# A change to a kernel

A Trainium2 kernel in raw Bass. Each change is traced through the code before it is run; then its result is given, and at the end why.

## The inputs

From the reference program:

~~~python
D_MODEL = 1024
BATCH = 1
SEQ = 1024
DEPTH = 2
N_MIXERS = 2
RMS_EPS = 1e-6
ROPE_THETA = 10000.0
Q_BLOCK = 128
MAX_POS_OFFSET = 4096
DA_HEADS = 8
DA_QK_DIM = 64
DA_V_DIM = 2 * DA_QK_DIM
DA_WIDTH = DA_HEADS * DA_V_DIM
MLA_HEADS = 8
MLA_Q_LORA = 384
MLA_KV_LORA = 256
MLA_NOPE = 128
MLA_ROPE = 64
MLA_V = 128
MLA_WIDTH = MLA_HEADS * MLA_V
MLA_IN = MLA_Q_LORA + MLA_KV_LORA + MLA_ROPE + MLA_WIDTH
DEPTH_2 = 1
HEAD_DIM = 64
A_GROUPS = 4
A_WIDTH = A_GROUPS * HEAD_DIM
CHUNK = 128
B_HEADS = 6
B_WIDTH = B_HEADS * HEAD_DIM
DIL_PAIRS = ((128, 1), (512, 4), (2048, 16))
C_HEADS_PER_GROUP = 2
C_GROUPS = len(DIL_PAIRS)
C_HEADS = C_GROUPS * C_HEADS_PER_GROUP
C_WIDTH = C_HEADS * HEAD_DIM
C_DILATIONS = tuple(d for (w, d) in DIL_PAIRS for _ in range(C_HEADS_PER_GROUP))
N_OFFSETS = DIL_PAIRS[0][0] // DIL_PAIRS[0][1] + 1
MIX_WIDTH = A_WIDTH + B_WIDTH + C_WIDTH
IN_WIDTH = 2 * A_WIDTH + 3 * B_WIDTH + 3 * C_WIDTH
D_FF = 2816
CONV_WIDTH = 3
EPS = 1e-6
def setup_inputs(seed=0):
    out = dict(first_inputs(seed))
    for name, value in second_inputs(seed + 1).items():
        if name != "x":
            out[name + "_2"] = value
    return out
def setup_inputs(seed=0):
    import zlib
    import numpy as np
    out = dict(_drawn_inputs(seed))
    spreads = {}
    factors = {'norm_g0': 5.215,
     'lam_q1': 125.824,
     'lam_k1': 64.0,
     'lam_q2': 8.0,
     'lam_k2': 8.0,
     'subln_g': 5.964,
     'ada_b1': 4.129,
     'norm_g1': 8.0,
     'q_a_norm_g': 8.0,
     'kv_a_norm_g': 8.0,
     'g_sgu_2': 5.542,
     'conv_b_2': 4.265,
     'b_sp_2': 2.851}
    for name, (base, spread) in spreads.items():
        noise = np.random.default_rng([zlib.crc32(name.encode()), seed]).standard_normal(out[name].shape)
        drawn = base * np.exp(spread * noise) if base else spread * noise
        out[name] = __import__('jax').numpy.asarray(drawn.astype(out[name].dtype))
    for name, factor in factors.items():
        out[name] = (out[name] * factor).astype(out[name].dtype)
    return out
~~~

## The kernel

This version passes the check below. Parts that the changes do not touch are left out, as marked.

~~~python
import math
from contextlib import ExitStack
import numpy as np
import concourse.bass as bass
from concourse import mybir
F32 = mybir.dt.float32
F32R = mybir.dt.float32r
I32 = mybir.dt.int32
ALU = mybir.AluOpType
ACT = mybir.ActivationFunctionType
AX = mybir.AxisListType
P = 128
S = 1024
D = 1024
NT = D // P
HALF = 512
EPS = 1e-6
HEADS = 8
KVEC = 3
# ... lines 20 to 23 left out
def vector_pieces():
    at, pieces, column = 0, [], {}
    for name, rows in VECTORS:
        column[name] = at
# ... lines 28 to 43 left out
    before = (127 - c < r).astype(np.float32)
# ... lines 45 to 55 left out
def _build(nc, A, out, consts, ctx):
    def sem(name):
        return ctx.enter_context(nc.semaphore(name))
    def wait(e, s, value):
        if isinstance(value, int) and value <= 0:
            return
        e.wait_ge(s, value)
# ... lines 63 to 78 left out
    def view(at, *dims):
        n = math.prod(dims)
        first, area = next((f, t) for f, end, t in areas if f <= at and at + n <= end)
        v = area[:, at - first:at - first + n]
        if len(dims) == 2:
            v = v.rearrange("p (a b) -> p a b", a=dims[0])
        elif len(dims) == 3:
            v = v.rearrange("p (a b c) -> p a b c", a=dims[0], b=dims[1])
        return v
# ... lines 88 to 90 left out
    XT = view(xt_at, NT, S)
    h_at = take(2 * NT * S)
    HH, HL = rounded("h_high", h_at, NT, S), rounded("h_low", h_at + NT * S, NT, S)
    Hact = view(h_at + NT * S, NT, S)
    g_at = take(NT * S)
    G = view(g_at, NT, S)
# ... lines 97 to 108 left out
    ones = view(take(P), P)
    pieces, column, nvec = vector_pieces()
    VC = view(take(KVEC * P), KVEC * P)
    mod = view(take(96), 96)
    small = view(take(64), 64)
    eps_c, one_c, zero_c = small[:, 0:1], small[:, 1:2], small[:, 2:3]
# ... lines 115 to 124 left out
    blocks, before, neg_before, causal = (masks[:, i * P:(i + 1) * P] for i in range(4))
# ... lines 126 to 134 left out
    class Region:
        def __init__(self, *pieces):
            self.pieces = [list(p) for p in (pieces or (TAIL,))]
# ... lines 138 to 150 left out
    PS = ctx.enter_context(nc.psum_tensor("PS", [P, 8, HALF], F32))
    def banks(b, n=1):
        return PS[:, b:b + n, :].rearrange("p b c -> p (b c)")
    def col(name, i=0, n=1):
        return VC[:, column[name] + i:column[name] + i + n]
# ... lines 156 to 158 left out
    in_ld = [sem(f"in_ld{i}") for i in range(14)]
# ... lines 160 to 167 left out
    SQA, SQ, RR = (view(sc_at + i * S, S) for i in (5, 6, 7))
    diag_r = NB[0]
    SQA2, SQ2, R12 = (view(sc_at + i * S, S) for i in (2, 3, 4))
    ang, tn, tr = (view(sc_at + i * S, S) for i in (2, 3, 4))
# ... lines 172 to 176 left out
    rstd_tok = small[:, 32:40]
# ... lines 178 to 356 left out
    def exp_and_log(e):
        e.preload_act_table_set("natural_log_exp_and_others")
    def scalar_setup(e):
        exp_and_log(e)
        for t in range(NT):
# ... lines 362 to 368 left out
            if t == 4:
                e.wait_ge(s["vt_tr"], 1)
                e.activation(VC[:, 0:nvec], banks(6)[:, 0:nvec], ACT.Copy).then_inc(s["vt_ev"], 1)
                e.drain()
                e.activation(silu_c, VC[:, 0:16], ACT.Exp, scale=-1.0).then_inc(s["silu"], 1)
        e.drain()
        e.wait_ge(s["rope"], 1)
        e.activation(rstd_tok, rstd_tok, ACT.Ln, bias=eps_c, scale=1.0 / D)
        e.drain()
        e.activation(rstd_tok, rstd_tok, ACT.Exp, scale=-0.5).then_inc(s["rstd0"], 1)
        e.wait_ge(s["lam"], 1)
        e.activation(lam_s[:, 0:1], lam_s[:, 0:1], ACT.Exp).then_inc(s["lam"], 1)
        e.activation(lam_s[:, 1:2], lam_s[:, 1:2], ACT.Exp).then_inc(s["lam"], 1)
# ... lines 382 to 385 left out
    def mod_products(e, m, c_at, ks=range(NT)):
        for k in ks:
            c = silu_c[:, c_at + k:c_at + k + 1]
            if k == 0:
                e.wait_ge(in_ld[9], 16 * m - 160)
# ... lines 391 to 407 left out
    def split_high(e, src, w, arrived, freed):
        e.wait_ge(*arrived)
        if freed is not None:
            wait(e, *freed)
        e.activation(w[0][:, :, :], src, ACT.Copy).then_inc(s["ws_high"], 1)
    def split_low(e, src, w, n):
        e.wait_ge(s["ws_high"], n + 1)
        e.tensor_tensor(w[1][:, :, :], src, w[0][:, :, :].bitcast(F32), ALU.subtract).then_inc(s["ws_low"], 1)
    norm_sems = [sem("norm_" + n) for n in ("sumsq", "rstd", "scaled", "ready", "high")]
    norm_total = dict(ss=0, rr=0, hn=0, hs=0, nh=0)
    def norm_base(**more):
        base = dict(norm_total)
        for name, n in more.items():
            norm_total[name] += n
        return [base[n] for n in ("ss", "rr", "hn", "hs", "nh")]
    def norm(ready, region, width, tiles, src, dst, gain, shift, sqa, bk):
        ss, rr, hn, hs, nh = norm_sems
        bs, br, bn, b, bh = norm_base(ss=sqa is not None, rr=1, hn=tiles * (shift is not None), hs=tiles,
                                      nh=tiles * (dst is None))
        def tensor(e):
            e.wait_ge(*ready)
            for h in range(2):
                last = e.matmul(banks(bk + h), ones, sqa[:, h * HALF:(h + 1) * HALF], start=True, stop=True)
            last.then_inc(ss, 1)
        def scalar(e, scalar_after=None):
            if sqa is not None:
                e.wait_ge(ss, bs + 1)
                e.activation(region, banks(bk, 2), ACT.Ln, bias=eps_c, scale=1.0 / width)
                e.drain()
                e.activation(region, region, ACT.Exp, scale=-0.5).then_inc(rr, 1)
            if shift is not None:
                for t in range(tiles):
                    if scalar_after is not None and t == 1:
                        scalar_after(e)
                    e.wait_ge(hn, bn + t + 1)
                    if dst is not None:
                        e.activation(dst(t), dst(t), ACT.Identity, bias=shift(t)).then_inc(hs, 1)
                    else:
                        e.activation(HH[:, t, :], NB[t % 2], ACT.Identity, bias=shift(t)).then_inc(nh, 1)
        def vector(e, after_tile=None, before_four=None):
            e.wait_ge(rr, br + 1)
# ... lines 449 to 453 left out
            for t in range(tiles):
# ... lines 455 to 464 left out
                e.scalar_tensor_tensor(NB[t % 2], src(t), gain(t), region, ALU.mult, ALU.mult).then_inc(hn, 1)
# ... lines 466 to 471 left out
        return dict(tensor=tensor, scalar=scalar, vector=vector, ready=(hs, b))
# ... lines 473 to 477 left out
    def keep_x(e, turn, ready):
        e.wait_ge(*ready)
        e.dma_start(x_kept.rearrange("t p n -> p t n"), XT[:, :, :]).then_inc(s["x_kept"], 16)
        if turn:
            e.wait_ge(*norm3.first_rstd)
            e.dma_start(r_kept, RR).then_inc(s["x_kept"], 16)
    def fetch_x(e, turn, free):
# ... lines 485 to 487 left out
        e.dma_start(XT[:, :, :], x_kept.rearrange("t p n -> p t n")).then_inc(s["x_back"], 16)
        if turn:
            e.dma_start(RR, r_kept).then_inc(s["x_back"], 16)
    op_sems = [sem("op_" + n) for n in ("done", "out", "sq", "sq_used", "g_high", "g_low")]
    op_count = [0, 0, 0]
    norm_mid = sem("norm_mid")
    class OutProj:
        def __init__(self, weight, row0, kt, gate_at, squares, raw_free, split_free, src_ready, x_back, g2, early=0, early_ready=(),
                     final=None, rescale=False):
            self.final, self.rescale = final, rescale
            self.kt, self.gate_at, self.squares = kt, gate_at, squares
            self.raw_free, self.split_free, self.src_ready, self.x_back, self.g2 = raw_free, split_free, src_ready, x_back, g2
            self.early, self.early_ready = early, early_ready
            self.w = A[weight][row0:row0 + kt * P, :].rearrange("(t p) n -> p t n", p=P)
            self.full, self.fb = slot_full, arrivals(4, 4)
            self.tile = new_tiles(8)
            (self.done, self.ev, self.sq, self.squ, self.gh, self.gl) = op_sems
            self.b, self.bs, self.bg = op_count
            op_count[0] += 1
            op_count[1] += bool(squares)
            op_count[2] += kt if g2 is H2 else 0
            self.finished = (self.done, 16 * self.b + 16)
            self.squared = (self.squ, 9 * self.bs + 8)
# ... lines 511 to 514 left out
        def sync(self, e, between=None):
            for j in range(2):
                wait(e, s["ws_low"], self.tile - 1 + j)
                for sm, v in self.raw_free:
                    wait(e, sm, v)
                e.dma_start(self.raw(j), self.w[:, :, j * P:(j + 1) * P]).then_inc(self.full[j], 16)
            if between is not None:
                between(e)
            with e.Fori(0, 3) as it:
                for j in range(2):
                    e.wait_ge(s["ws_low"], 2 * it + (self.tile + j + 1))
                    e.dma_start(self.raw(j), self.w[:, :, bass.ds(2 * P * it + (2 + j) * P, P)]).then_inc(self.full[j], 16)
        def parts(self, j):
            return tuple(x[:, 0:self.kt, :] for x in split[j])
        def first_pe(self, e):
            for sm, v in self.early_ready:
                wait(e, sm, v)
            for ks in (range(self.early), range(self.early, self.kt)):
                if ks[0]:
                    for sm, v in self.src_ready:
                        wait(e, sm, v)
                for j in range(2):
                    if not ks[0]:
                        e.wait_ge(s["ws_low"], self.tile + j + 1)
                        e.wait_ge(self.ev, 9 * self.b + 1 + j)
# ... lines 540 to 552 left out
        def tile_pe(self, e, n, j, first=False):
            e.wait_ge(s["ws_low"], n + (self.tile + 1))
            e.wait_ge(self.ev, n + (9 * self.b + 1))
# ... lines 556 to 562 left out
        def tensor(self, e):
            if self.early:
                self.first_pe(e)
            else:
                for sm, v in self.src_ready:
                    wait(e, sm, v)
                self.tile_pe(e, 0, 0, True)
                self.tile_pe(e, 1, 1)
            with e.Fori(1, 3) as it:
                for j in range(2):
                    self.tile_pe(e, 2 * it + j, j)
            self.tile_pe(e, 6, 0)
            if self.halves is None:
                self.tile_pe(e, 7, 1)
            else:
                self.last_pe(e)
        def last_pe(self, e):
            e.wait_ge(s["ws_low"], 7 + (self.tile + 1))
            e.wait_ge(self.ev, 7 + (9 * self.b + 1))
            for h in range(2):
# ... lines 583 to 592 stand in the diff
        def tile_act(self, e, n, j, more):
            if self.squares:
                e.wait_ge(self.ev, n + (9 * self.b + 3))
                last = e.activation(SQ, sq_of(XT[:, bass.ds(n, 1), :]), ACT.Square)
                if self.final is not None:
                    last = e.activation(SQ2, sq_of(XT[:, bass.ds(n, 1), :]), ACT.Square,
                                        scale=VC[:, bass.ds(n + column[self.final], 1)])
                last.then_inc(self.sq, 1)
            if more:
                self.high(e, n + 2, j)
        def first_high(self, e, j):
            for sm, v in self.split_free:
                wait(e, sm, v)
# ... lines 606 to 608 left out
        def scalar(self, e):
            for j in range(2):
                if not self.early:
                    self.first_high(e, j)
                if j == 0 and self.g2 is H2:
                    for sm, v in self.src_ready:
                        wait(e, sm, v)
                    for k in range(self.early, self.kt):
                        self.g_high(e, k)
            with e.Fori(0, 3) as it:
                for j in range(2):
                    self.tile_act(e, 2 * it + j, j, True)
            self.tile_act(e, 6, 0, False)
            if self.halves is None:
                self.tile_act(e, 7, 1, False)
        def tile_scale(self, e, n):
            if self.rescale:
                x = sq_of(XT[:, bass.ds(n, 1), :])
                e.scalar_tensor_tensor(x, x, VC[:, bass.ds(n + column["final_norm_g"], 1)], RR, ALU.mult, ALU.mult)
                e.drain()
        def tile_dve(self, e, n, j, more):
            self.tile_scale(e, n)
            for h in range(2):
                e.wait_ge(self.done, 2 * n + (16 * self.b + h + 1))
                x = sq_of(XT[:, bass.ds(n, 1), h * HALF:(h + 1) * HALF])
                last = e.scalar_tensor_tensor(x, banks(2 * j + h), mod[:, bass.ds(n + self.gate_at, 1)], x,
                                              ALU.mult, ALU.add)
            last.then_inc(self.ev, 1)
            if more:
                split_low(e, self.raw(j), self.parts(j), n + (self.tile + 2))
            if self.squares:
                e.wait_ge(self.sq, n + (9 * self.bs + 1))
                last = e.tensor_tensor(SQA, SQA, SQ, ALU.add)
                if self.final is not None:
# ... lines 643 to 648 stand in the diff
            if self.squares:
                e.drain()
                e.memset(SQA, 0.0)
                if self.final is not None:
                    e.memset(SQA2, 0.0)
                e.drain()
            for j in range(2):
                if not self.early:
                    self.first_low(e, j)
                if j == 0 and self.g2 is H2:
                    for k in range(self.early, self.kt):
# ... lines 660 to 668 stand in the diff
                e.sem_inc(self.ev, 1)
    class NormHalves:
        def __init__(self, out, bank_at, gain, shift):
# ... lines 672 to 677 stand in the diff
            self.region = R12 if self.fused else RR
            self.ready = (self.hs, self.bhs)
            self.first_rstd = (self.rr, self.brr + n - 1)
            self.x_final = (out.ev, 9 * out.b + 11)
        def cols(self, h):
            return slice(h * HALF, (h + 1) * HALF)
        def stat_pe(self, e, h):
            o = self.out
            if h == 0:
                e.wait_ge(o.ev, 9 * o.b + 9)
            e.wait_ge(o.squ, 9 * o.bs + 8 + h)
            n = 1 + self.fused
            for i, x in enumerate((SQA, SQA2)[0:n]):
                last = e.matmul(banks(self.bank_at + n * h + i), ones, x[:, self.cols(h)], start=True, stop=True)
            last.then_inc(self.ss, 1)
        def square(self, e, h):
            o, c = self.out, self.cols(h)
            e.wait_ge(o.ev, 9 * o.b + 10 + h)
            last = e.activation(SQ[:, c], XT[:, 7, c], ACT.Square)
            if self.fused:
                last = e.activation(SQ2[:, c], XT[:, 7, c], ACT.Square, scale=col(o.final, 7))
            last.then_inc(o.sq, 1)
        def rstd(self, e, h):
            c, n = self.cols(h), 1 + self.fused
            e.wait_ge(self.ss, self.bss + h + 1)
            e.activation(RR[:, c], banks(self.bank_at + n * h), ACT.Ln, bias=eps_c, scale=1.0 / D)
            e.drain()
            e.activation(RR[:, c], RR[:, c], ACT.Exp, scale=-0.5).then_inc(self.rr, 1)
        def second_rstd(self, e, h):
            c = self.cols(h)
            e.wait_ge(norm_mid, h + 1)
            e.activation(R12[:, c], R12[:, c], ACT.Ln, bias=eps_c, scale=1.0 / D)
            e.drain()
            e.activation(R12[:, c], R12[:, c], ACT.Exp, scale=-0.5).then_inc(self.rr, 1)
        def high(self, e, h, t):
            i, c = NT * h + t, self.cols(h)
            e.wait_ge(self.hn, self.bhn + i + 1)
            e.activation(HH[:, t, c], NB[t % 2][:, c], ACT.Identity, bias=self.shift(t)).then_inc(self.nh, 1)
        def scalar(self, e):
            self.square(e, 0)
            self.rstd(e, 0)
            self.square(e, 1)
            if self.fused:
                self.second_rstd(e, 0)
            for t in range(NT):
                self.high(e, 0, t)
                if t == 3:
                    self.rstd(e, 1)
                if t == 5 and self.fused:
                    self.second_rstd(e, 1)
            for t in range(NT):
                self.high(e, 1, t)
        def evacuate(self, e, h):
            o, c = self.out, self.cols(h)
            e.wait_ge(o.done, 16 * o.b + 15 + h)
            e.scalar_tensor_tensor(XT[:, 7, c], banks(2 + h), mod[:, 7 + o.gate_at:8 + o.gate_at], XT[:, 7, c],
                                   ALU.mult, ALU.add).then_inc(o.ev, 1)
        def add(self, e, h):
            o, c = self.out, self.cols(h)
            e.wait_ge(o.sq, 9 * o.bs + 8 + h)
            last = e.tensor_tensor(SQA[:, c], SQA[:, c], SQ[:, c], ALU.add)
            if self.fused:
                last = e.tensor_tensor(SQA2[:, c], SQA2[:, c], SQ2[:, c], ALU.add)
            last.then_inc(o.squ, 1)
        def middle(self, e, h):
            c = self.cols(h)
            e.wait_ge(self.rr, self.brr + 2 * h + 1)
            e.tensor_tensor(R12[:, c], banks(self.bank_at + 2 * h + 1), RR[:, c], ALU.mult)
            e.drain()
            e.tensor_tensor(R12[:, c], R12[:, c], RR[:, c], ALU.mult).then_inc(norm_mid, 1)
        def both(self, e, h):
            c = self.cols(h)
            e.wait_ge(self.rr, self.brr + 2 * h + 2)
# ... lines 751 to 763 left out
        def vector(self, e):
# ... lines 765 to 773 left out
            else:
                e.wait_ge(self.rr, self.brr + 1)
# ... lines 776 to 785 left out
            else:
                e.wait_ge(self.rr, self.brr + 2)
# ... lines 788 to 791 left out
    slot_full = [sem(f"slot_full{i}") for i in range(4)]
# ... lines 793 to 798 left out
    def sq_of(x):
        return x.rearrange("p a b -> p (a b)")
    next_split = (rounded("next_high", g_at + 4 * S, NT, P), rounded("next_low", g_at + 5 * S, NT, P))
    def pe_two_tiles(e, halves, bk, done):
        for h in range(2):
            for k in range(NT):
                e.wait_ge(halves.ready[0], halves.ready[1] + NT * h + k + 1)
# ... lines 806 to 812 left out
    def mod_pe(e, m, bk, acc=None, n=3):
# ... lines 814 to 819 left out
    def mod_out(e, m, first, bias, bk, n=3):
        e.wait_ge(s["md_pe"], m + 2)
        e.tensor_tensor(mod[:, bass.ds(first, n)], banks(bk)[:, 0:n],
                        VC[:, bass.ds(bias, n)], ALU.add).then_inc(s["md_out"], 1)
    def diff_attention():
        R = Region((xt_at, NT * S), TAIL)
# ... lines 826 to 829 left out
        QN, KN, VR = (R(S) for _ in range(3))
# ... lines 831 to 834 left out
        SQt, RR, OS = R(HALF), R(HALF), R(HALF)
# ... lines 836 to 838 left out
        pj, pjA = sem("da_proj_done"), sem("da_proj_read")
        swp, swf, zs = sem("da_swapped"), sem("da_swap_used"), sem("da_z_silu")
        qkr, qkh, kcp = sem("da_qk_ready"), sem("da_qk_high"), sem("da_k_copied")
        sc, mx, ex, pr = sem("da_scores"), sem("da_max"), sem("da_exp"), sem("da_probs")
        tr = [sem("da_tr0"), sem("da_tr1")]
        te = [sem("da_tr_out_dve"), sem("da_tr_out_act")]
        pv, osd, ss, ln, rr, gt = (sem("da_" + n) for n in ("pv", "o_copied", "o_sumsq", "o_ln", "o_rstd", "o_gated"))
        mod_ld, mod_used = in_ld[5], sem("da_mod_used")
# ... lines 847 to 849 left out
        SCALE = 64 ** -0.5
        PJ = 4
        COLUMNS = [3 * D // P, 0, D // P, 2 * D // P]
        Q, V_AT = 2, 6
# ... lines 854 to 860 left out
        def load_mod(e, h, part):
            ks = MOD_PARTS[part]
            wait(e, mod_used, 3 * h + part)
            w = A["ada_w1"].rearrange("(t p) n -> p t n", p=P)
            e.dma_start(mod_stage[:, 0:len(ks), :], w[:, ks[0]:ks[-1] + 1, bass.ds(MCH * h, MCH)]).then_inc(mod_ld, 16)
        def sync(e):
# ... lines 867 to 893 left out
            e.wait_ge(pj, 8 * HEADS)
            e.dma_start(gate_b, w_cols("ada_w0", 2 * D + HALF, HALF)).then_inc(gate_ld[1], 16)
# ... lines 896 to 910 left out
        def pe_first(e):
            e.wait_ge(s["ws_low"], base + 2)
            for k in range(NT):
                e.wait_ge(n0_ready[0], n0_ready[1] + k + 1)
                for c in range(4):
                    last = mm3(e, banks(c), split[c // 2], k, H2, slice((c % 2) * HALF, (c % 2 + 1) * HALF),
                               k == 0, k == NT - 1)
                    if k == NT - 1:
                        last.then_inc(pj, 1)
                if k == 1:
                    shift_columns(e, 1)
            for c in range(4, 8):
# ... lines 923 to 926 left out
                last.then_inc(pj, 1)
# ... lines 928 to 930 left out
        def pe_chunk(e, hh, c):
# ... lines 932 to 937 left out
            last.then_inc(pj, 1)
        def turn_index(h, q):
            return 9 * h + (q if q == 0 else q + 1)
        def pe_v(e, hh):
            e.wait_ge(pjA, 8 * hh + 8)
            for g in range(2):
# ... lines 944 to 947 left out
                last.then_inc(tr[g], 1)
        def pe_scores(e, h, q):
# ... lines 950 to 952 left out
            wait(e, ex, 8 * h + q)
# ... lines 954 to 1008 left out
        def tensor(e):
            pe_first(e)
            pe_head(e, 0, None, 1)
            with e.Fori(1, HEADS - 1) as it:
                pe_head(e, it, it - 1, it + 1)
            pe_head(e, HEADS - 1, HEADS - 2, None)
            pe_trans(e, HEADS - 1, 7)
            mod_pe(e, HEADS + 3, PJ, gate_b[:, 0, :], 4)
            pe_pv(e, HEADS - 1, 3)
            pe_sumsq(e, HEADS - 1, 1)
# ... lines 1019 to 1051 left out
        def halves(c):
# ... lines 1053 to 1139 left out
        def dve_rope(e, hh, c):
            n = c % 2
            hs = slice(n * HALF, (n + 1) * HALF)
            dst = (QN if c < Q + 2 else KN)[:, hs]
# ... lines 1144 to 1266 left out
        return dict(sync=sync, tensor=tensor, scalar=scalar, vector=vector, pj=pj, gated=(gt, 17),
                    first_high=first_high, first_low=first_low, scored=(sc, 8 * HEADS), probs_read=(tr[1], 9 * HEADS))
    RANKQ, RANKC = 3, 2
# ... lines 1270 to 1272 left out
    QA, CK = RT(RANKQ, S), RT(RANKC, S)
# ... lines 1274 to 1279 left out
    def latent_input(slots_free, halves):
# ... lines 1281 to 1284 left out
        pj, ev, swp = sem("li_proj"), sem("li_out"), sem("li_swapped")
        squ, ss, rr, kd, kh = (sem("li_" + n) for n in ("sq_used", "sumsq", "rstd", "k_rope", "k_high"))
        ready = sem("li_ready")
        dst = [QA[:, i, :] for i in range(RANKQ)] + [CK[:, i, :] for i in range(RANKC)]
# ... lines 1289 to 1294 left out
        def sync(e):
            for i in range(TILES):
                wait(e, s["ws_low"], base - 1 + i)
                load(e, i)
# ... lines 1299 to 1351 left out
        def scalar(e):
            for i in range(TILES):
# ... lines 1354 to 1356 left out
                bk = 2 * (i % 3)
# ... lines 1358 to 1378 left out
        def vector(e):
# ... lines 1380 to 1382 left out
            for i in range(TILES):
# ... lines 1384 to 1390 left out
                elif i == KP:
                    bk = 2 * (i % 3)
# ... lines 1393 to 1407 left out
        return dict(sync=sync, tensor=tensor, scalar=scalar, vector=vector, pj=(pj, TILES), ready=ready,
                    read=(ev, KP + HEADS),
                    lows=base + TILES, first_high=first_high, first_low=first_low)
    class Head:
        def __init__(self, h, half, odd):
            self.h, self.half, self.odd = h, half, odd
            self.sets = 6 * h + 2 * half + 6
            self.lows = 4 * h + 2 * half + 6
            self.turn = 2 * odd
        def next(self):
            return Head(self.h + 1, self.half + self.odd, 1 - self.odd)
    def latent_attention(li):
        R = Region((h_at + NT * MCH, 2 * NT * S - NT * MCH), tuple(RT.pieces[0]))
        X = Region((raw_at, 2 * NT * P + 64), (split_at, 4 * NT * P))
        QNH, QNL, KNH, KNL = ([rounded(f"{name}{i}", R.at(S), S) for i in range(2)]
# ... lines 1423 to 1433 left out
        pj, qh, low, rlA = sem("la_proj"), sem("la_high"), sem("la_low"), sem("la_v_read")
        qs = sem("la_rope_high")
        sc, mx, ex, pr = sem("la_scores"), sem("la_max"), sem("la_exp"), sem("la_probs")
        tr, te = sem("la_tr"), sem("la_tr_out")
        pv, gt = sem("la_pv"), sem("la_gated")
        SCALE = (P + ROPE_W) ** -0.5
        SET = 4
        MOD_AT = {0: range(0, 3), 1: range(3, 6), 2: range(6, 8), 4: range(0, 2), 5: range(2, 6), 6: range(6, 8)}
        INIT = {"R0": 0, "R1": 1, "Q0": 2, "Q1": 3, "K0": 5, "K1": 6}
# ... lines 1443 to 1574 left out
        def tensor(e):
            e.wait_ge(li["ready"], 1)
            e.wait_ge(*li["read"])
            t0 = Head(0, 0, 0)
            for name in INIT:
                pe_set(e, t0, name, True)
            pe_scores(e, t0, 0)
            pe_head(e, t0, None)
            with e.Fori(0, 3) as it:
                pe_head(e, Head(2 * it + 1, it, 1), Head(2 * it, it, 0))
                pe_head(e, Head(2 * it + 2, it + 1, 0), Head(2 * it + 1, it, 1))
            pe_head(e, Head(7, 3, 1), Head(6, 3, 0), False)
            pe_pv(e, Head(7, 3, 1), 3)
# ... lines 1588 to 1592 left out
        def act_set(e, t, name, init=False):
            n = t if init or name[0] == "V" else t.next()
            x = int(name[1])
            src = banks(INIT[name] if init else SET)
# ... lines 1597 to 1607 left out
            else:
                dst = (QNH if name[0] == "Q" else KNH)[n.odd]
# ... lines 1610 to 1637 left out
        def scalar(e):
            t0 = Head(0, 0, 0)
            for name in INIT:
                act_set(e, t0, name, True)
                if name == "R1":
                    act_rope(e, t0, 0, 2)
            act_exp(e, t0, 0)
            act_head(e, t0)
            with e.Fori(0, 3) as it:
                act_head(e, Head(2 * it + 1, it, 1))
                act_head(e, Head(2 * it + 2, it + 1, 0))
            act_head(e, Head(7, 3, 1), False)
        def dve_set(e, t, name, init=False):
# ... lines 1651 to 1654 left out
            src = banks(INIT[name] if init else SET)
# ... lines 1656 to 1725 left out
        return dict(sync=sync, tensor=tensor, scalar=scalar, vector=vector, pj=(pj, 56), gated=(gt, 17))
    A_W = 256
    B_AT, C_AT, QKV = 2 * A_W, 2 * A_W + 3 * 384, 384
    def spatial_gating(slots_free, halves):
        R = Region(*MIXING)
# ... lines 1731 to 1735 left out
        pj, act, ss, rr, vn, wm = (sem("sg_" + n) for n in ("proj", "act", "sumsq", "rstd", "v_normed", "w_masked"))
# ... lines 1737 to 1744 left out
        def sync(e):
            load(e, 2)
            load(e, 3)
            e.wait_ge(halves.ready[0], halves.ready[1] + 2 * NT)
            e.wait_ge(s["x_kept"], 48)
            e.dma_start(WSP, A["w_sp_2"].rearrange("g t s -> t g s")).then_inc(ld, 16)
            for g in range(4):
                for n in range(NT):
                    e.dma_start(BSP[64 * (g % 2):64 * (g % 2) + 64, g // 2, n * P:(n + 1) * P],
                                A["b_sp_2"][g:g + 1, :].to_broadcast([64, P])).then_inc(ld, 16)
        def tensor(e):
# ... lines 1756 to 1774 left out
            for i in range(2):
                e.wait_ge(vn, i + 1)
                for n in range(NT):
                    if i == 1 and n == 4:
                        e.wait_ge(tev, 1)
                    bk = (5, 6, 7, 4)[2 * i + n // 4]
# ... lines 1781 to 1800 left out
        def scalar(e):
            e.wait_ge(s["x_kept"], 48)
            for i in range(4):
# ... lines 1804 to 1806 left out
                dst = VG[:, i, :] if i < 2 else UG[:, i - 2, :]
# ... lines 1808 to 1845 left out
        return dict(sync=sync, tensor=tensor, scalar=scalar, vector=vector, pj=pj, fin=fin,
                    first_sync=first_sync, first_high=first_high, first_low=first_low)
    MX = Region(*MIXING)
    QB, KB = [MX(S), MX(S)], [MX(S), MX(S)]
    VR, VB = MX(S), MX(NT, P)
# ... lines 1851 to 1887 left out
    def mix_read(e, p, c):
        e.wait_ge(mp_pj, 6 * p + c + 1)
        n = c % 2
        if p < 3:
            if c < 2:
                last = e.activation(QB[p % 2][:, n * HALF:(n + 1) * HALF], banks(PJ), ACT.Copy)
            else:
                dst = KB[p % 2] if c < 4 else VR
# ... lines 1896 to 1906 left out
    def mix_rope(e, p, c):
        n, t = c % 2, p - 3
        hs = slice(n * HALF, (n + 1) * HALF)
        dst = dilated((QB if c < 2 else KB)[p % 2], t, n)
# ... lines 1911 to 1915 left out
    def stick_breaking(prev):
        R = Region(*mixing_rest)
# ... lines 1918 to 1923 left out
        tr, te, pv, oe = (sem("sb_" + n) for n in ("tr", "tr_out", "pv", "o_out"))
        SCALE = 64 ** -0.5
# ... lines 1926 to 2078 left out
        return dict(tensor=tensor, scalar=scalar, vector=vector, oe=(oe, 6))
    def dilated_windows(prev, gating, early_parts):
        R = Region(*mixing_rest)
        E = [R(2, HALF) for _ in range(2)]
        LS = R(3, S)
# ... lines 2084 to 2089 left out
        tr, te, pv, oe = (sem("dw_" + n) for n in ("tr", "tr_out", "pv", "o_out"))
        fin, old, new = sem("dw_done"), sem("dw_two"), sem("dw_three")
        SCALE = 64 ** -0.5
# ... lines 2093 to 2153 left out
        def tensor(e):
            pe_scores(e, 0)
            for u in range(STEPS):
                t, m = divmod(u, BATCHES)
                if u + 1 < STEPS:
                    pe_scores(e, u + 1)
                pe_trans(e, u)
                pe_parts(e, t, PARTS[m][0])
                if m == 0:
                    pe_v(e, t)
                    pe_parts(e, t, PARTS[m][1])
                    pe_pv(e, u)
                else:
                    pe_pv(e, u)
                    pe_parts(e, t, PARTS[m][1])
        def act_v(e, t):
            e.wait_ge(tr, 5 * t + 2)
            e.activation(VB, banks(5, 2).rearrange("p (a b) -> p a b", a=NT), ACT.Copy).then_inc(te, 1)
        def act_exp(e, u):
            b = u % 2
            e.wait_ge(mx, u + 1)
            for i in range(2):
                a, z = places(u)[i]
                for j in range(2):
                    n = 2 * i + j
                    last = e.activation(E[b][:, j, a:z], banks(2 * b + j)[:, a:z], ACT.Exp, bias=negmax[b][:, n:n + 1],
                                        scale=SCALE, accum_out=rowsum[b][:, n:n + 1])
            last.then_inc(ex, 1)
            e.drain()
            e.activation(lse[b], rowsum[b], ACT.Ln).then_inc(lg, 1)
        def act_evac(e, u):
            n = sum(widths(u))
            e.wait_ge(tr, turn(u) + 1)
# ... lines 2187 to 2196 left out
        def act_o(e, u):
            t = u // BATCHES
            e.wait_ge(pv, u + 1)
            dst, f = sorted_back(G[:, 5 + t, :], u)
            e.activation(dst, f(banks(7)[:, 0:2 * P]), ACT.Copy)
            dst, f = sorted_back(LS[:, t, :], u)
            e.activation(dst, f(banks(7)[:, 2 * P:4 * P]), ACT.Copy).then_inc(oe, 1)
# ... lines 2204 to 2210 left out
        def act_two(e):
            for n in range(2):
                e.wait_ge(old, n + 1)
                e.activation(LS[:, n, :], LS[:, n, :], ACT.Exp).then_inc(new, 1)
        def act_three(e, h):
            for i, x in enumerate((M01, LS[:, 2, :])):
                e.wait_ge(old, 3 + 3 * h + i)
                e.activation(half(x, h), half(x, h), ACT.Exp).then_inc(new, 1)
# ... lines 2219 to 2221 left out
            e.activation(half(Z, h), half(Z, h), ACT.Exp, scale=-1.0).then_inc(new, 1)
# ... lines 2223 to 2264 left out
        def dve_probs(e, u):
# ... lines 2266 to 2278 left out
            wait(e, pv, u)
# ... lines 2280 to 2346 left out
        return dict(tensor=tensor, scalar=scalar, vector=vector, fin=(fin, 2), free=(pv, STEPS))
    D_FF = 2816
    FT = D_FF // P
    GROUPS = [6, 6, 5, 5]
    GH, GL = rounded("ffn_high", g_at, 6, S), rounded("ffn_low", sc_at, 6, S)
    ff_sems = [sem("ff_" + n) for n in ("proj", "read", "conv", "conv_used", "silu", "product", "high", "written")]
    def feed_forward(j0, count, last_low, split_free, halves, g_free):
        R = Region((sc_at + 6 * S, scratch - 6 * S))
# ... lines 2355 to 2360 left out
        pj, rd, cv, cu, sl, pd, hi, wr = ff_sems
        BK = 4
        def sync(e):
            for i in range(2):
                e.wait_ge(s["ws_low"], last_low + i)
                e.dma_start(raw[i], w_cols("w_up_2", i * D_FF + j0 * P, P)).then_inc(full[i], 16)
            with e.Fori(0, count - 1) as it:
                for i in range(2):
                    e.wait_ge(s["ws_low"], 2 * it + (base + i + 1))
                    e.dma_start(raw[i], w_cols("w_up_2", it * P + (i * D_FF + (j0 + 1) * P), P)).then_inc(full[i], 16)
# ... lines 2371 to 2374 left out
        def pe_tile(e, it, i):
# ... lines 2376 to 2381 left out
            last.then_inc(pj, 1)
        def tensor(e):
            if halves is not None:
                pe_first(e)
            with e.Fori(0 if halves is None else 1, count) as it:
                for i in range(2):
                    pe_tile(e, it, i)
        def tap(w, i, it):
            return VC[:, bass.ds(it + (column["conv_w_2"] + w * 2 * FT + i * FT + j0), 1)]
        def act_tile(e, it, down):
            for i in range(2):
                e.wait_ge(pj, 2 * it + (2 * j0 + i + 1))
                e.wait_ge(cu, 2 * it + (2 * j0 + i + 1))
                e.activation(U[i][:, 2:S + 2], banks(BK + 2 * i, 2), ACT.Copy)
                e.activation(AC[i], banks(BK + 2 * i, 2), ACT.Identity, scale=tap(2, i, it),
                             bias=VC[:, bass.ds(it + (column["conv_b_2"] + i * FT + j0), 1)]).then_inc(rd, 1)
                if down is None:
                    split_high(e, raw[i], split[i], (full[i], 16 * it + (fb[i] + 32)), None)
                else:
                    down.high(e, i, i, False)
# ... lines 2402 to 2404 left out
            e.activation(GH[:, bass.ds(it, 1), :].rearrange("p a b -> p (a b)"), T, ACT.Copy).then_inc(hi, 1)
        def first_high(e):
            if j0 == 0:
                e.sem_inc(rd, 2)
            for i in range(2):
                split_high(e, raw[i], next_split if i == 1 and halves is not None else split[i], (full[i], fb[i] + 16),
                           split_free[i])
        def first_low(e):
            for i in range(2):
                split_low(e, raw[i], next_split if i == 1 and halves is not None else split[i], base + i)
        def scalar(e, down):
            e.wait_ge(*g_free)
            with e.Fori(0, count - 1) as it:
                act_tile(e, it, None)
            act_tile(e, count - 1, down)
        def dve_tile(e, it, down):
            for i in range(2):
# ... lines 2422 to 2427 left out
                if down is None:
                    split_low(e, raw[i], split[i], 2 * it + (base + 2 + i))
                else:
                    down.first_low(e, i)
# ... lines 2432 to 2438 left out
            e.tensor_tensor(GL[:, bass.ds(it, 1), :].rearrange("p a b -> p (a b)"), T,
                            GH[:, bass.ds(it, 1), :].rearrange("p a b -> p (a b)").bitcast(F32),
                            ALU.subtract).then_inc(wr, 1)
        def vector(e, down):
            e.wait_ge(*g_free)
            for i in range(2):
                e.memset(U[i][:, 0:2], 0.0)
            e.drain()
            if j0 == 0:
                e.sem_inc(cu, 2)
            with e.Fori(0, count - 1) as it:
# ... lines 2450 to 2483 stand in the diff
    shift_col = lambda first: (lambda t: mod[:, first + t:first + t + 1])
    norm0 = norm(None, banks(6, 2), D, NT, xt, None, gain_col, shift_col(0), None, 6)
    n0_ready = norm0["ready"]
    diff = diff_attention()
    out0 = OutProj("w_out0", 0, NT, 16, True, [], [(diff["pj"], 64)], [diff["gated"]], 16, H2)
    norm1 = NormHalves(out0, 6, gain_col, shift_col(24))
    latent_in = latent_input([out0.slot_done(0), None], norm1)
    latent = latent_attention(latent_in)
    out1 = OutProj("w_out1", 0, NT, 24 + 16, True, [latent["gated"]], [latent["pj"], latent["gated"]],
                   [latent["gated"]], None, H2, final="final_norm_g")
    norm3 = NormHalves(out1, 4, gain_col, shift_col(48))
# ... lines 2495 to 2503 left out
    norm4 = NormHalves(out2, 0, lambda t: gains[:, 8 + t:9 + t], shift_col(72))
    ffn, prev, started, j0 = [], out2, norm4, 0
    for count in GROUPS:
        up = feed_forward(j0, count, prev.tile + 7,
                          [prev.slot_done(0), None if started is not None else prev.slot_done(1)], started, prev.finished)
        down = OutProj("w_down_2", j0 * P, count, 88, j0 + count == FT, [], [(up["pj"], 2 * (j0 + count))],
# ... lines 2510 to 2517 stand in the diff
        diff["sync"](e)
        out0.sync(e, lambda e: fetch_x(e, 0, [diff["scored"], diff["probs_read"]]))
        latent_in["sync"](e)
        latent["sync"](e)
        out1.sync(e)
        gating["first_sync"](e)
        e.dma_start(masks, consts[:, P + 2:]).then_inc(s["mask_ld"], 16)
        e.dma_start(posi2, A["positions_2"].to_broadcast([P, S])).then_inc(s["pos_ld"], 16)
        keep_x(e, 1, norm3.x_final)
        gating["sync"](e)
        mix_sync(e)
# ... lines 2529 to 2536 stand in the diff
        scalar_setup(e)
        diff["first_high"](e)
        scalar_tables(e)
        norm0["scalar"](e, lambda e: shift_rows_scalar(e, 1))
        diff["scalar"](e)
        out0.scalar(e)
# ... lines 2543 to 2550 left out
        stick["scalar"](e)
        windows["scalar"](e)
        out2.scalar(e)
        ffn[0][0]["first_high"](e)
        norm4.scalar(e)
        for i, (up, down) in enumerate(ffn):
# ... lines 2557 to 2566 stand in the diff
        diff["first_low"](e)
        vector_scale(e)
        gain_vector(e, 0, 8, "norm_g0")
        norm0["vector"](e, None, lambda e: shift_out(e, 1))
        diff["vector"](e)
        out0.vector(e)
        gain_vector(e, 0, 32, "norm_g1")
# ... lines 2574 to 2579 left out
        e.tensor_tensor(gains[:, 0:8], gains[:, 0:8], col("final_norm_g", 0, 8), ALU.mult)
# ... lines 2581 to 2588 left out
        windows["vector"](e)
        out2.vector(e)
        e.drain()
        ffn[0][0]["first_low"](e)
        norm4.vector(e)
        for i, (up, down) in enumerate(ffn):
            if i:
# ... lines 2596 to 2603 stand in the diff
        tensor_setup(e)
        diff["tensor"](e)
        out0.tensor(e)
        latent_in["tensor"](e)
        latent["tensor"](e)
        out1.tensor(e)
        gating["tensor"](e)
        stick["tensor"](e)
        windows["tensor"](e)
        out2.tensor(e)
# ... lines 2614 to 2621 stand in the diff
        "w_sp_2", "b_sp_2", "w_out_2", "g_ffn_2", "w_up_2", "conv_w_2", "conv_b_2", "w_down_2", "g_final_2"]
def kernel(**inputs):
    import concourse.bacc as _bacc
    from concourse.bass_utils import run_bass_kernel_spmd as _run
    nc = _bacc.Bacc("TRN2", target_bir_lowering=False, num_devices=1)
    arrays, args = {}, {}
    for name in _INS:
# ... lines 2629 to 2633 left out
        elif name in ("c", "c_2"):
            ap = ap.rearrange("a n -> (a n)")
        elif name == "conv_w_2":
            ap = ap.rearrange("a w n -> (a w n)")
        elif name in ("b_ada_2", "g_mix_2", "g_sgu_2", "g_ffn_2", "conv_b_2"):
# ... lines 2639 to 2643 left out
    out = nc.dram_tensor("out_0", (1, S, D), F32, kind="ExternalOutput").ap()
# ... lines 2645 to 2647 left out
~~~

## The check

Each version is built for the chip and then run in the instruction-level simulator with its race detector on. The run must end, and the outputs must be finite and agree with the reference within bounds. A version can fail by a data race, a semaphore race, a deadlock, NaN or inf, wrong values, a read of memory that it has not written, or a refusal by the build. The simulator fills memory that was never written with NaN and refuses most reads of bytes that still belong to an earlier tile. The race detector takes semaphore waits and drains, with what follows from them, as order. Queue order serves between TensorE's matmuls and transposes, except in the row-tile case below; on another engine it does not order a compute instruction's write after an earlier compute instruction's read, whatever the distance. It also counts as data races, when nothing orders them, two engines on one PSUM bank and 32-partition quadrant, reads included; two matmuls from different row tiles of one tiling mode into one bank and quadrant; and two Pool instructions in which different Q7 cores both read or both write the same 16 partitions, the cores being counted from each operand's start partition. A wait on an engine's compute instruction covers its earlier compute instructions. Most reads of SBUF or PSUM bytes last written under another tensor's name are refused, padding included.

## Change 1, to the kernel above

~~~diff
--- before.py
+++ after.py
@@ -583,10 +583,15 @@
                 for k in range(self.kt):
                     last = mm3(e, banks(2 + h), split[1], k, self.g2, slice(h * HALF, (h + 1) * HALF),
                                k == 0, k == self.kt - 1)
-                    if h == 1 and k == 4:
+                    if h == 1 and k == self.halves.stat_k:
                         self.halves.stat_pe(e, 0)
                 last.then_inc(self.done, 1)
         halves = None
+        final_gain = None
+        def scale_done(self, e, n):
+            e.wait_ge(self.sq, n + (9 * self.bs + 1))
+            x = sq_of(XT[:, bass.ds(n, 1), :])
+            e.tensor_scalar(x, x, VC[:, bass.ds(n + column[self.final_gain], 1)], None, ALU.mult)
         def high(self, e, n, j, freed=True):
             split_high(e, self.raw(j), self.parts(j), (self.full[j], 8 * n + (self.fb[j] + 16 - 8 * j)),
                        (self.done, 2 * n + (16 * self.b - 2)) if freed else None)
@@ -643,6 +648,18 @@
                     last = e.tensor_tensor(SQA2, SQA2, SQ2, ALU.add)
                 last.then_inc(self.squ, 1)
                 e.drain()
+        def tiles_dve(self, e):
+            if self.final_gain is None:
+                with e.Fori(0, 3) as it:
+                    for j in range(2):
+                        self.tile_dve(e, 2 * it + j, j, True)
+                return
+            with e.Fori(0, 2) as it:
+                for j in range(2):
+                    self.tile_dve(e, 2 * it + j, j, True)
+                    self.scale_done(e, 2 * it + j)
+            for j in range(2):
+                self.tile_dve(e, 4 + j, j, True)
         def vector(self, e):
             if self.b == 0:
                 e.sem_inc(self.ev, 2)
@@ -660,9 +677,7 @@
                         self.g_low(e, k)
             if self.x_back is not None:
                 e.wait_ge(s["x_back"], self.x_back)
-            with e.Fori(0, 3) as it:
-                for j in range(2):
-                    self.tile_dve(e, 2 * it + j, j, True)
+            self.tiles_dve(e)
             self.tile_dve(e, 6, 0, False)
             if self.halves is None:
                 self.tile_dve(e, 7, 1, False)
@@ -672,6 +687,7 @@
             self.out, self.bank_at, self.gain, self.shift = out, bank_at, gain, shift
             self.fused = out.final is not None
             out.halves = self
+            self.stat_k = 4
             self.ss, self.rr, self.hn, self.hs, self.nh = norm_sems
             n = 2 + 2 * self.fused
             self.bss, self.brr, self.bhn, self.bhs, self.bnh = norm_base(ss=2, rr=n, hn=2 * NT, hs=2 * NT, nh=2 * NT)
@@ -2450,34 +2466,80 @@
                 dve_tile(e, it, None)
             dve_tile(e, count - 1, down)
         return dict(first_high=first_high, first_low=first_low, sync=sync, tensor=tensor, scalar=scalar, vector=vector, pj=pj, written=(wr, j0 + count))
-    def output(ready):
-        O = [view(g_at, S), view(g_at + S, S)]
-        tr, cp = sem("out_tr"), [sem("out_cp_dve"), sem("out_cp_act")]
-        stored = in_ld[7:9]
-        def tensor(e):
-            e.wait_ge(ready[0], ready[1] + NT)
+    class OutTail(NormHalves):
+        O = [view(h_at + t * S, S) for t in range(NT)]
+        GB = view(h_at + NT * S, HALF)
+        R_TOK = rstd_tok
+        PAIR = (0, 4, 2)
+        def __init__(self, out, up_done):
+            self.up_done = up_done
+            self.out, self.bank_at, self.fused, self.stat_k = out, 6, False, 3
+            out.halves, out.final_gain = self, "g_final_2"
+            self.ss, self.rr = norm_sems[0:2]
+            self.bss, self.brr = norm_base(ss=2, rr=2)[0:2]
+            self.tr, self.cp = sem("out_tr"), [sem("out_cp_dve"), sem("out_cp_act")]
+            self.stored, self.gain_ld = in_ld[7], in_ld[8]
+        def load_gain(self, e):
+            e.wait_ge(*self.up_done)
+            e.dma_start(self.GB, A["g_final_2"][HALF:D].rearrange("(o n) -> o n", o=1).to_broadcast([P, HALF])).then_inc(self.gain_ld, 16)
+        def sync(self, e):
             for t in range(NT):
                 for g in range(2):
-                    wait(e, cp[g], t - 1)
+                    e.wait_ge(self.cp[g], t + 1)
+                e.dma_start(out[t * P:(t + 1) * P, :], self.O[t]).then_inc(self.stored, 16)
+            e.wait_ge(self.stored, 16 * NT + 16)
+        def stat_pe(self, e, h):
+            o = self.out
+            e.wait_ge(o.squ, 9 * o.bs + 8 + h)
+            for j in range(4):
+                t = 4 * h + j
+                last = e.matmul(banks(self.bank_at + h)[:, j:j + 1], SQA[:, t * P:(t + 1) * P], ones[:, 0:1],
+                                start=True, stop=True)
+            last.then_inc(self.ss, 1)
+        def tensor(self, e):
+            o = self.out
+            for t in range(NT):
+                if t == 0:
+                    e.wait_ge(o.ev, 9 * o.b + 10)
+                elif t == 2:
+                    e.wait_ge(o.ev, 9 * o.b + 11)
+                elif t == 3:
+                    self.stat_pe(e, 1)
+                bk = self.PAIR[t % 3]
+                for g in range(2):
+                    wait(e, self.cp[1 - g], t - 2)
                     for j in range(4):
-                        last = e.transpose(banks(2 * (t % 2) + g)[:, j * P:(j + 1) * P],
+                        last = e.transpose(banks(bk + g)[:, j * P:(j + 1) * P],
                                            XT[:, 4 * g + j, t * P:(t + 1) * P], ident)
-                last.then_inc(tr, 1)
-        def copies(e, g):
+                last.then_inc(self.tr, 1)
+        def rstd(self, e, h):
+            r = self.R_TOK[:, 4 * h:4 * h + 4]
+            e.wait_ge(self.ss, self.bss + h + 1)
+            e.activation(r, banks(self.bank_at + h)[:, 0:4], ACT.Ln, bias=eps_c, scale=1.0 / D)
+            e.drain()
+            e.activation(r, r, ACT.Exp, scale=-0.5).then_inc(self.rr, 1)
+            e.drain()
+        def scalar(self, e):
+            self.square(e, 0)
+            self.rstd(e, 0)
+            self.square(e, 1)
             for t in range(NT):
-                e.wait_ge(tr, t + 1)
-                wait(e, stored[t % 2], 16 * (t // 2) + 16)
-                dst, src = O[t % 2][:, g * HALF:(g + 1) * HALF], banks(2 * (t % 2) + g)
-                last = e.tensor_copy(dst, src) if g == 0 else e.activation(dst, src, ACT.Copy)
-                last.then_inc(cp[g], 1)
-        def sync(e):
+                if t == 3:
+                    self.rstd(e, 1)
+                e.wait_ge(self.tr, t + 1)
+                e.activation(self.O[t][:, 0:HALF], banks(self.PAIR[t % 3]), ACT.Identity,
+                             scale=self.R_TOK[:, t:t + 1], bias=zero_c).then_inc(self.cp[1], 1)
+        def vector(self, e):
+            for h in range(2):
+                self.evacuate(e, h)
+                self.add(e, h)
+            e.wait_ge(self.gain_ld, 32)
             for t in range(NT):
-                for g in range(2):
-                    e.wait_ge(cp[g], t + 1)
-                e.dma_start(out[t * P:(t + 1) * P, :], O[t % 2]).then_inc(stored[t % 2], 16)
-            for i in range(2):
-                e.wait_ge(stored[i], 16 * NT // 2 + 16)
-        return dict(sync=sync, tensor=tensor, scalar=lambda e: copies(e, 1), vector=lambda e: copies(e, 0))
+                if t in (0, 4):
+                    e.wait_ge(self.rr, self.brr + 1 + t // 4)
+                e.wait_ge(self.tr, t + 1)
+                e.scalar_tensor_tensor(self.O[t][:, HALF:S], banks(self.PAIR[t % 3] + 1), self.R_TOK[:, t:t + 1],
+                                       self.GB, ALU.mult, ALU.mult).then_inc(self.cp[0], 1)
     xt = lambda t: XT[:, t, :]
     ht = lambda t: Hact[:, t, :]
     gain_col = lambda t: gains[:, t:t + 1]
@@ -2510,8 +2572,7 @@
                        [up["written"]], None, (GH, GL), count - 1, [(up["written"][0], up["written"][1] - 1)])
         ffn.append((up, down))
         prev, started, j0 = down, None, j0 + count
-    norm5 = norm(down.squared, RR, D, NT, xt, xt, lambda t: col("g_final_2", t), None, SQA, 0)
-    result = output(norm5["ready"])
+    result = OutTail(down, (up["pj"], 2 * FT))
     @blk.sync
     def _(e):
         sync_setup(e)
@@ -2529,8 +2590,8 @@
         out2.sync(e, lambda e: fetch_x(e, 1, [windows["free"]]))
         for up, down in ffn:
             up["sync"](e)
-            down.sync(e)
-        result["sync"](e)
+            down.sync(e, None if down.halves is None else result.load_gain)
+        result.sync(e)
     @blk.scalar
     def _(e):
         scalar_loads(e)
@@ -2557,10 +2618,10 @@
             if i:
                 up["first_high"](e)
             up["scalar"](e, down)
+            if down.halves is not None:
+                exp_and_log(e)
             down.scalar(e)
-        exp_and_log(e)
-        norm5["scalar"](e)
-        result["scalar"](e)
+        result.scalar(e)
     @blk.vector
     def _(e):
         vector_setup(e)
@@ -2596,8 +2657,7 @@
                 up["first_low"](e)
             up["vector"](e, down)
             down.vector(e)
-        norm5["vector"](e)
-        result["vector"](e)
+        result.vector(e)
     @blk.tensor
     def _(e):
         e.sem_inc(s["md_pe"], 1)
@@ -2614,8 +2674,7 @@
         for up, down in ffn:
             up["tensor"](e)
             down.tensor(e)
-        norm5["tensor"](e)
-        result["tensor"](e)
+        result.tensor(e)
 _INS = ["x", "c", "positions", "ada_w0", "ada_b0", "norm_g0", "w_in0", "lam_q1", "lam_k1", "lam_q2", "lam_k2",
         "subln_g", "w_out0", "ada_w1", "ada_b1", "norm_g1", "w_in1", "q_a_norm_g", "w_q_b", "kv_a_norm_g", "w_kv_b",
         "w_out1", "final_norm_g", "c_2", "positions_2", "w_ada_2", "b_ada_2", "g_mix_2", "w_in_2", "g_sgu_2",
~~~

### Trace

1. Inventory, in diff order.
 - `last_pe`: the in-loop `stat_pe(e, 0)` moves from k == 4 to `self.halves.stat_k`.
 - `OutProj` gains `final_gain` and `scale_done` (DVE multiplies XT tile n in place by a VC column).
 - `tiles_dve` replaces the Fori. With a final gain, it runs tiles 0..3 with scaling, then 4 and 5 unrolled.
 - `NormHalves.stat_k = 4`.
 - `output` and norm5 go. `OutTail` comes: O[0..7] at `h_at`, GB at `h_at + NT*S`, R_TOK = `rstd_tok`, bank pairs (0,4,2), stat banks 6 and 7, semaphores ss, rr, out_tr, cp, in_ld[7], in_ld[8].
 - Sync passes `load_gain` as `between`. Scalar moves `exp_and_log` before the last `down.scalar`. All engines call `result`.

2. `ev` count. The start value is 2, each OutProj adds 9, and tile n ends at 9b+3+n. Tile 6 gives 9b+9, and `evacuate` gives 9b+10 and 9b+11. The last down used to run `tile_dve(7)` plus `sem_inc`; it now takes the halves path, with the same total. `last_pe` waits for 9b+8, which is tile 5 leaving banks 2 and 3. That agrees.

3. Does `last_pe` reach `stat_pe(0)` with count 5? k runs 0..4 and stat_k = 3, so it is reached in h = 1. It waits squ 9bs+8, from `add(0)`, which waits sq 9bs+8, from `square(0)`, which waits ev 9b+10, from `evacuate(0)`, which waits done 16b+15, posted after h = 0. Nothing in that chain needs h = 1, and DVE runs `add(0)` before `evacuate(1)`. No cycle.

4. `scale_done`, n = 0, 1, 2, 3. ACT posts sq = n+9bs+1 after Square has read XT[n], and `e.wait_ge(self.sq, n + (9 * self.bs + 1))` precedes the multiply. The earlier DVE write of XT[n] is covered because ACT waited for that tile's ev, and `tile_dve` ends in `e.drain()`. The squares therefore see unscaled data. The column `g_final_2` + n matches the removed `col("g_final_2", t)`. Tiles 4 and 5 with plain ints follow the form already used for tile 6.

5. Which output half gets which gain? Transposes for g = 0 take XT tiles 0..3, already scaled, and ACT multiplies by R_TOK only. For g = 1 they take tiles 4..7, unscaled, and DVE multiplies by R_TOK and GB = g_final_2[512:1024]. Each channel gets its gain once.

6. Statistics. `matmul(banks(6+h)[:, j:j+1], SQA[:, t*P:(t+1)*P], ones[:, 0:1])` gives SQA.T @ 1: on partition p, the channel sum of token t*128+p. ACT turns columns 0..3 into R_TOK[:, 4h..4h+3] with scale 1/D. After the transpose, tokens lie on partitions, so R_TOK[:, t:t+1] is the right scalar. Four `start=True` matmuls share bank 6. The Trainium skill's PSUM page says first_mm clears bits and not data, and each column is a single-matmul group, so earlier columns keep their values. `add(1)` writes SQA columns 512 and up while `stat_pe(0)` reads 0..511: disjoint.

7. Banks under the transposes.
 - t=0 writes banks 0,1. The wait ev ≥ 9b+10 is past tile 6's reads and past the evacuation of XT[:,7,0:512], and it covers the DVE scalings issued before it.
 - t=1 writes banks 4,5, last read by the feed-forward ACT copies. PE waited `up["written"]` as src_ready, DVE's wr follows ACT's GH write, and that write follows those reads.
 - t=2 writes banks 2,3 after ev 9b+11, so both tile-7 reads are over.
 - t=3 returns to banks 0,1 and waits cp[1] ≥ 1 for g=0 and cp[0] ≥ 1 for g=1. cp[1] is the ACT reader of the first bank, cp[0] the DVE reader of the second.
 - t=7 writes banks 4,5 and waits cp ≥ 5, which is t=4 read. Correct.
 ACT and DVE always read different banks. `stat_pe(1)` writes bank 7.

8. Could the tail deadlock? PE t=3 first waits squ 9bs+9, from `add(1)`, fed by `square(1)`, which ACT issues before its t loop. ACT t=3 runs `rstd(1)`, whose ss came before PE's t=3 transposes. Those need cp ≥ 1, from ACT t=0 and DVE t=0. DVE t=0 needs gain_ld 32, rr+1 and tr 1. DVE t=4 needs rr+2, posted by ACT at t=3. It progresses.

9. `load_gain` sits after the first two weight loads on the sync queue and waits pj ≥ 2*FT = 44. PE's pj is 2 per iteration over 22 iterations: 44. The last up tiles need only up loads already issued; `down.high(e, i, i, False)` needs the two loads issued before `between`. Tiles 2..7 load later, with no circular wait.

10. Bytes at `h_at`. HH and HL are feed-forward inputs, last read by PE in the last up. GB's DMA waits pj 44, and the O writers wait `tr`, later PE work. O[0..7] take `h_at`..+8S and GB starts at +8S, so they do not overlap. Each O half is written before `sync` reads it (both cp ≥ t+1), and O and GB are read under the names that wrote them. The area table is left out; `Hact` shows that the second half is viewable.

11. R_TOK: Ln, drain, Exp, drain, so ACT's own scale operand is fresh, and DVE waits rr. `rstd(1)` writes columns 4..7 while DVE reads 0..3. Whether another name shares small[:, 32:40] is left out.

12. Semaphore bases. The old code waited 16*(t//2)+16 on in_ld[7] and in_ld[8], so both rest at 16. Eight stores bring in_ld[7] to 144 = 16*NT+16, and one load brings in_ld[8] to 32. Only full totals are waited for, so no partial sum can mislead. `norm_base` now hands norm5's place to OutTail, the last user.

13. Legality. `g_final_2` is not among the vectors named in the printed flattening branches, and a 1-D slice reshaped to [1, 512] broadcasts like `b_sp_2`. ACT Identity with pointer scale and bias is ordinary. The STT has one PSUM tensor input. The class-body comprehension uses only enclosing-function and module names, and `out` in `sync` is the kernel's output. Moving the table preload ahead leaves Copy and Square under the set that `scalar_setup` loads, with Ln and Exp following.

14. Weighing. No fault was found. The riskiest new access is the in-place scaling of XT against ACT's Square and PE's transpose; the first closes by the sq wait, the second by `e.wait_ge(o.ev, 9 * o.b + 10)`. The reuse of HH/HL closes by pj 44 and `tr`. What remains open is the unseen area split and small-column layout. The forecast is a pass.

Verdict before the run: it passes the check (chance of passing: 87 in 100).

### Result

The version passed the check. It also gave the right result on a Trainium2 chip.

## Why change 1 passed

A near version failed with a data race:

~~~text
PsumBankConflict: PSUM bank conflict (core 0): PE WRITE(PS) and the earlier Activation READ(PS) both use PSUM bank 0, partitions 0-31, and nothing orders them: the earlier instruction is Activation instruction #1606 and engine PE is only synchronized with Activation instructions through #1605.
Prior Instruction I-3583 : ACT Activation wait:S[out_tr]>=1 out=[dt.float32@activations_50_set:[[16384, 128], [1, 512]]] in=[dt.float32@PS_set:[[4096, 128], [1, 512]], dt.float32@rest_54_set+2794:[[14224, 128], [1, 1]], dt.float32@rest_54_set+2824:[[14224, 128], [1, 1]], 0] func=ActivationFunctionType.Identity  update:S[out_cp_act]++1
[cut]
~~~

From that version to this one:

~~~diff
--- before.py
+++ after.py
@@ -2508,5 +2508,5 @@
                 bk = self.PAIR[t % 3]
                 for g in range(2):
-                    wait(e, self.cp[g], t - 2)
+                    wait(e, self.cp[1 - g], t - 2)
                     for j in range(4):
                         last = e.transpose(banks(bk + g)[:, j * P:(j + 1) * P],
~~~

The easiest place to break is the reuse of PSUM banks in `OutTail.tensor`. `PAIR = (0, 4, 2)` brings t = 3 back to banks 0 and 1. Bank `bk` (g = 0) is read by ACT, which posts `cp[1]`. Bank `bk + 1` (g = 1) is read by DVE, which posts `cp[0]`. So `wait(e, self.cp[1 - g], t - 2)` makes PE wait for `cp[1]` ≥ 1 before it rewrites bank 0, and for `cp[0]` ≥ 1 before bank 1.

The near version waited for `cp[g]`. At t = 3, g = 0, that is DVE's count for bank 1, and it says nothing of ACT's read of bank 0. Its message names this pair: PE WRITE against Activation READ I-3583 on bank 0, with `wait:S[out_tr]>=1` (t = 0) and update `out_cp_act`. PE was synchronized with Activation only through #1605, and that read is #1606. The g = 1 wait on `cp[1]` comes after the bank 0 transposes are issued, too late.

The deciding rule is in the check's text and the skill's PSUM page: two engines on one bank and quadrant need ordering. The page says that such overlap raises `PSUM_COLLISION` on the chip; the near version on a chip is not run. This version passed in both places.

The trace in hindsight. The forecast was right. Step 7 decided it: it matched each bank to its reader and counter, and its numbers recount: t = 3 needs count 1, t = 7 needs 5 for the reads of t = 4 in banks 4 and 5. Step 8's progress argument holds on the same counters.



Step 14 named the in-place scaling of XT as the riskiest access, while the near version broke at the bank reuse that step 7 had closed. Steps 10 and 11 rested partly on the left-out area table and small-column layout; the pass raises no fault there. Step 13's reading of the `g_final_2` shape leaned on partly printed branches, and the build accepted it.

To carry over. When one PE loop fills two PSUM banks that different engines drain, check for each bank that the wait before its rewrite is on the counter its own reader posts, or on one from which the end of that read follows. A wait placed before the second bank's write does not protect the first.
